# A change to a kernel

A Trainium2 kernel in raw Bass. Each change is traced through the code before it is run; then its result is given, and at the end why.

## The inputs

From the reference program:

~~~python
D_MODEL = 1024
BATCH = 1
SEQ = 256
DEPTH = 2
N_EVEN = (DEPTH + 1) // 2
N_ODD = DEPTH // 2
MLSTM_HEADS = 4
MLSTM_HEAD_DIM = 128
MLSTM_W = MLSTM_HEADS * MLSTM_HEAD_DIM
MLSTM_CHUNK = 128
CONV_K = 4
NSA_HEADS = 8
NSA_GROUPS = 2
NSA_HPG = NSA_HEADS // NSA_GROUPS
NSA_HEAD_DIM = 64
NSA_W = NSA_HEADS * NSA_HEAD_DIM
NSA_KV_W = NSA_GROUPS * NSA_HEAD_DIM
CMP_LEN = 32
CMP_STRIDE = 16
CMP_HIDDEN = 128
SEL_BLOCK = 64
SEL_TOPK = 16
WINDOW = 512
Q_BLOCK = 128
ROPE_THETA = 500000.0
ROPE_DIM = NSA_HEAD_DIM // 4
EVEN_MIX_W = MLSTM_W + NSA_W
MLSTM_SPLITS = (MLSTM_W,) * 5 + (MLSTM_HEADS, MLSTM_HEADS)
NSA_SPLITS = (NSA_W,) + (NSA_KV_W,) * 6 + (3 * NSA_HEADS, NSA_W)
MLSTM_COLS = sum(MLSTM_SPLITS)
NSA_COLS = sum(NSA_SPLITS)
EVEN_IN_COLS = MLSTM_COLS + NSA_COLS
HGRN_HEADS = 8
HGRN_HEAD_DIM = 128
HGRN_W = HGRN_HEADS * HGRN_HEAD_DIM
HGRN_CHUNK = 64
ODD_IN_COLS = 4 * HGRN_W
EPS = 1e-6
NEG = -1e30
DEPTH_2 = 1
N_META = 16
BLOCK = 128
HEAD_DIM = 64
D_FF = 2816
def setup_inputs(seed=0):
    out = dict(first_inputs(seed))
    for name, value in second_inputs(seed + 1).items():
        if name != "x":
            out[name + "_2"] = value
    return out
def setup_inputs(seed=0):
    import zlib
    import numpy as np
    out = dict(_drawn_inputs(seed))
    spreads = {}
    factors = {'mlstm_conv_b': 8.0,
     'mlstm_head_norm': 8.0,
     'nsa_q_norm': 8.0,
     'nsa_k_norm': 8.0,
     'cmp_k_pos': 8.0,
     'cmp_v_pos': 3.322,
     'hgrn_head_norm': 4.989,
     'ffn1_norm_2': 7.26,
     'mix_norm_2': 4.452,
     'rwkv_w_up_2': 4.806,
     'rwkv_k_k_2': 200.0,
     'rwkv_k_a_2': 3.846,
     'rwkv_lnx_w_2': 195.586,
     'rwkv_lnx_b_2': 194.794,
     'ffn2_norm_2': 27.916,
     'final_norm_2': 22.902}
    for name, (base, spread) in spreads.items():
        noise = np.random.default_rng([zlib.crc32(name.encode()), seed]).standard_normal(out[name].shape)
        drawn = base * np.exp(spread * noise) if base else spread * noise
        out[name] = __import__('jax').numpy.asarray(drawn.astype(out[name].dtype))
    for name, factor in factors.items():
        out[name] = (out[name] * factor).astype(out[name].dtype)
    return out
~~~

## The kernel

This version passes the check below. Parts that the changes do not touch are left out, as marked.

~~~python
from contextlib import ExitStack
import numpy as np
import concourse.bass as bass
from concourse import mybir
F32 = mybir.dt.float32
F32R = mybir.dt.float32r
BF16 = mybir.dt.bfloat16
U32 = mybir.dt.uint32
ALU = mybir.AluOpType
ACT = mybir.ActivationFunctionType
AX = mybir.AxisListType
P = 128
# ... lines 13 to 15 left out
TM = 16
# ... lines 17 to 23 left out
SLOTS = 4
LEVELS = (1, 2, 4, 8, 16, 32, 64)
# ... lines 26 to 32 left out
H_UNITS = 32
# ... lines 34 to 39 left out
U_EO = U_E + E_UNITS + C_UNITS
U_H = U_EO + KT
U_HO = U_H + H_UNITS
# ... lines 43 to 48 left out
E_OZ = (23,) + tuple(range(28, 35))
# ... lines 50 to 56 left out
H_F, H_Q, H_Z0, H_IV, H_Z1 = 0, 8, 16, 17, 25
H_OWNER = "v" * 32
# ... lines 59 to 65 stand in the diff
P_Z = {12: 0, 15: 1, 18: 2, 21: 3}
P_VT = {13: 0, 16: 1, 19: 2, 22: 3}
# ... lines 68 to 70 left out
G_HO = G_H + H_UNITS
# ... lines 72 to 85 left out
    at, out = 0, {}
# ... lines 87 to 90 left out
VEC, NVEC = _offsets([
# ... lines 92 to 104 left out
def constants():
# ... lines 106 to 151 left out
    lev = [((row // (2 * b) == col // (2 * b)) & (row % (2 * b) < b) & (col % (2 * b) >= b)) for b in LEVELS]
# ... lines 153 to 162 left out
def pack(i):
# ... lines 164 to 179 left out
    at = [0]
# ... lines 181 to 232 left out
    vec = np.zeros((P, NVEC), np.float32)
# ... lines 234 to 275 left out
    return {"stream": stream, "vec": vec, "row": row, "mat": mat, "cst": constants(),
            "x": np.ascontiguousarray(x_in, np.float32)}
ONCE = {
    "TensorE": (
# ... lines 280 to 290 stand in the diff
    return (0, 1, 2) if b < TM else (0, 1)
def level_count(li, g):
# ... lines 293 to 298 left out
def sums_up_to(tag):
    return sum(SUMMED[n] - 1 for n in NORMS[:NORMS.index(tag) + 1])
def used_by(g):
# ... lines 302 to 306 left out
    for g0, u0, n in ((G_H, U_H, H_UNITS), (G_HO, U_HO, KT),
# ... lines 308 to 313 left out
def program(nc, stream, vec_d, row_d, mat_d, cst_d, x_d, out_d):
    with ExitStack() as ctx:
        def sb(name, shape, dt=F32, at=ctx):
            return at.enter_context(nc.sbuf_tensor(name, shape, dt))
        sems = {}
        def S(name):
            for engine, names in ONCE.items():
                if name in names:
                    name = engine + "_once"
            if name not in sems:
                sems[name] = ctx.enter_context(nc.semaphore(name))
            return sems[name]
        def once(name):
            for names in ONCE.values():
                if name in names:
                    return S(name), names.index(name) + 1
        ring = sb("ring", [P, SLOTS, KT * P])
        whi = sb("whi", [P, SLOTS, KT * P], F32R)
        wlo = sb("wlo", [P, SLOTS, KT * P], F32R)
# ... lines 333 to 338 stand in the diff
        own.close()
        fxH = sb("fxH", [P, KT, TT], F32R)
        fxL = sb("fxL", [P, KT, TT], F32R)
        sq = sb("sq", [P, KT, TT])
        vec = sb("vec", [P, NVEC])
# ... lines 344 to 362 left out
        th = sb("th", [P, 8, T], at=ev)
        flat_sq = sq[:].rearrange("p a b -> p (a b)")[:, 0:8 * T]
        oz = flat_sq.rearrange("p (a b) -> p a b", b=T)
# ... lines 366 to 368 left out
        rs = sb("rs", [P, 6, T], at=ev)
# ... lines 370 to 375 left out
        hm = sb("hm", [P, 4, T], at=ev)
# ... lines 377 to 389 left out
        flat_rs = rs[:].rearrange("p a b -> p (a b)")
# ... lines 391 to 395 left out
        hg = ExitStack()
# ... lines 397 to 399 left out
        hA = sb("hA", [P, 8, 2, P], at=hg)
        fK = sb("fK", [P, 8, T], at=hg)
        fQ = sb("fQ", [P, 8, T], at=hg)
        fZ = mixT[:, :, TM:TT]
        fC = flat_sq
# ... lines 405 to 411 stand in the diff
        ff = ExitStack()
        fH = sb("fH", [P, FT, TT], F32R, at=ff)
# ... lines 414 to 474 left out
            def step(ins, sem=own):
                key = next((e for e, names in ONCE.items() if sem in names), sem)
                n[key] = n.get(key, 0) + 1
                assert key == sem or once(sem)[1] == n[key], sem
                ins.then_inc(S(sem), 1)
                eng.wait_ge(S(sem), n[key])
# ... lines 481 to 483 left out
        def _(sp):
            for k in range(0, KT, 2):
                sp.dma_start(xT[:, k:k + 2, :], x_d[:, k:k + 2, :]).then_inc(S(f"x_in{k // 2}"), 16)
            sp.dma_start(vec[:], vec_d).then_inc(S("early_in"), 16)
            sp.dma_start(cst[:, 0:2 * P], cst_d[:, 0:2 * P]).then_inc(S("early_in"), 16)
            for s in range(SLOTS):
                sp.dma_start(ring[:, s, :], stream[s]).then_inc(S(f"w_ready{s}"), 16)
            sp.dma_start(row[:], row_d.broadcast_to([P, NROW])).then_inc(S("consts_in"), 16)
# ... lines 492 to 495 left out
            with sp.Fori(1, rounds) as it:
                for s in range(SLOTS):
                    sp.wait_ge(S("w_split"), it * SLOTS + (s + 1 - SLOTS))
                    sp.dma_start(ring[:, s, :], stream[it * SLOTS + s]).then_inc(S(f"w_ready{s}"), 16)
            for u in range(rounds * SLOTS, N_UNITS):
                sp.wait_ge(S("w_split"), u - SLOTS + 1)
                sp.dma_start(ring[:, u % SLOTS, :], stream[u]).then_inc(S(f"w_ready{u % SLOTS}"), 16)
# ... lines 503 to 507 left out
        def _(pool):
            def low(s, u):
                pool.wait_ge(S("w_high"), u + 1)
                nc.gpsimd.tensor_tensor(wlo[:, s, :], ring[:, s, :], whi[:, s, :].bitcast(F32),
                                        ALU.subtract).then_inc(S("w_split"), 1)
            def lows(u0, u1):
                r0, r1 = -(-u0 // SLOTS), u1 // SLOTS
                for u in range(u0, r0 * SLOTS):
                    low(u % SLOTS, u)
                if r1 > r0:
                    with pool.Fori(r0, r1) as it:
                        for s in range(SLOTS):
                            low(s, it * SLOTS + s)
                for u in range(r1 * SLOTS, u1):
                    low(u % SLOTS, u)
            def decays(lev):
                b = (LEVELS + (P,))[lev - 1]
                n = 8 * T // (2 * b)
                cv = fC.rearrange("p (n w) -> p n w", w=2 * b)
# ... lines 527 to 538 stand in the diff
                pool.wait_ge(S("sb_out"), 4)
                for i in range(2):
                    nc.gpsimd.tensor_copy(rGI[:, i], one).then_inc(S("r_fill"), 1)
                for li in range(5):
# ... lines 543 to 546 left out
                        pool.wait_ge(S("r_x"), level_count(li - 2, len(groups_at(RW_LEVELS[li - 2])) - 1))
                    m = C("rlev", 6 * 64)[:, (li + 1) * 64:(li + 2) * 64]
# ... lines 549 to 560 stand in the diff
            pool.wait_ge(S("r_u"), 3)
            lows(U_PO, N_UNITS)
        @block.tensor
        def _(pe):
# ... lines 565 to 570 left out
            def weights(u):
                pe.wait_ge(S("w_split"), u + 1)
                return [w[:, u % SLOTS, :].rearrange("p (k n) -> p k n", n=P) for w in (whi, wlo)]
# ... lines 574 to 595 left out
            def token_pair(u, g, ready):
                pe.wait_ge(S("w_split"), u + 2)
# ... lines 598 to 610 left out
            def norm(tag, n):
                i = NORMS.index(tag)
# ... lines 613 to 622 left out
                if tag in ("norm1", "mix"):
                    filler(3)
# ... lines 625 to 631 stand in the diff
                    if j in E_PAIRS:
                        token_pair(even_unit(j), G_E + j, ready)
# ... lines 634 to 659 left out
            def queries_ss():
                pe.wait_ge(*once("nqk_sq"))
# ... lines 662 to 666 left out
            def queries_rot():
# ... lines 668 to 693 left out
            def hidden_rows():
                pe.wait_ge(*once("gelu_ready"))
# ... lines 696 to 699 left out
            def second_layer():
                pe.wait_ge(*once("hx_f"))
# ... lines 702 to 706 left out
            def kc_ss():
                pe.wait_ge(*once("kc_sq"))
                mm(ps[:, 6, 256:256 + NCMP], C("blk"), kct[:, 1, :]).then_inc(S("kc_ss"), 1)
            def kc_rot():
                pe.wait_ge(*once("kc_n"))
                mm(ps[:, 6, 288:288 + NCMP], C("rot"), kct[:, 2, :]).then_inc(S("kc_rot"), 1)
            def forget_sums():
                pe.wait_ge(*once("logf"))
# ... lines 715 to 724 left out
            def mlstm_front(h):
                if h == 0:
                    pe.wait_ge(S("row_max"), 3)
                    pe.wait_ge(S("qk_ready"), 2)
# ... lines 729 to 739 left out
            def mlstm_back(h):
# ... lines 741 to 744 left out
                else:
                    pe.wait_ge(S("mlstm_h"), h)
# ... lines 747 to 752 left out
            def head_squares():
                pe.wait_ge(*once("mh_sq"))
                for h in range(4):
                    m = mm(ps[:, 4 + h, 0:T], C("ones"), rs[:, h, :])
                m.then_inc(S("mh_ss"), 1)
            def compressed_scores():
                pe.wait_ge(*once("kc_ready"))
# ... lines 760 to 766 left out
            def compressed_rows(qt):
                pe.wait_ge(*once("cmp_p"))
# ... lines 769 to 825 left out
            def project_halves():
                for h, half in enumerate(EO_HALVES):
                    for m in range(4):
                        wh, wl = weights(U_EO + 4 * h + m)
                        b = bank(G_EO + m) if h == 0 else (G_EO + m) % MM_BANKS
                        for i in range(2):
                            for n, k in enumerate(half):
# ... lines 833 to 841 stand in the diff
                for j in range(2, H_UNITS):
                    if j in H_PAIRS:
                        token_pair(U_H + j, G_H + j, ready)
                    elif j - 1 not in H_PAIRS:
                        feature_tile(U_H + j, G_H + j, TM, ready)
                    if j in LEVEL_AT:
                        level(LEVEL_AT[j])
            def level(lev):
                q = qkl[:, lev % 2, :].rearrange("p (h t w) -> p h t w", h=8, t=2)
                pe.wait_ge(S("lev_qk"), 2 * lev + 2)
                if lev < 8:
                    for j in range(16):
                        h, tt = j // 2, j % 2
                        key = q[:, h, tt, :] if lev else fK[:, h, tt * P:(tt + 1) * P]
                        query = q[:, h, tt, :] if lev else fQ[:, h, tt * P:(tt + 1) * P]
                        if lev and j % 4 == 0:
                            pe.wait_ge(S("lev_a"), 4 * (lev - 1) + j // 4 + 1)
# ... lines 859 to 868 left out
            def hgrn():
# ... lines 870 to 880 left out
                for j in range(4):
                    if j % 2 == 0:
                        pe.wait_ge(*once(("hg_sq", "hg_sq2")[j // 2]))
# ... lines 884 to 887 left out
            def ffn(tag, u0, g0, first, c0):
                d0 = drained("v", g0 - 1)
                xh, xl = acts(tag)
                def gate_up(it, f4):
                    for j in range(2 * f4, 2 * f4 + 2):
                        pe.wait_ge(S("w_split"), it * 8 + (u0 + j + 1))
# ... lines 894 to 1215 left out
        def _(act):
            step, act_n = in_order(act, "act_step")
            def func(out, in_, f, sem="act_step", **kw):
                step(nc.scalar.activation(out, in_, f, **kw), sem)
            LOG_EXP = "natural_log_exp_and_others"
            EXP_TANH = "exp_and_others"
            def square(tag, k, c0, n):
                if tag in LATE:
                    act.wait_ge(S("resid_x"), LATE.index(tag) * KT + k + 1)
# ... lines 1225 to 1231 left out
            def norm(tag, n):
                act.wait_ge(S("norm_ss"), NORMS.index(tag) + 1)
# ... lines 1234 to 1237 left out
                if tag in ("norm0", "norm1", "mix"):
                    for k in range(KT):
                        act.wait_ge(S("norm_x"), ("norm0", "norm1", "mix").index(tag) * KT + k + 1)
# ... lines 1241 to 1275 left out
            def high(v, it=0):
                act.wait_ge(S(f"w_ready{v % SLOTS}"), it * (8 // SLOTS * 16) + 16 * (v // SLOTS + 1))
                nc.scalar.activation(whi[:, v % SLOTS, :], ring[:, v % SLOTS, :], ACT.Copy).then_inc(S("w_high"), 1)
# ... lines 1279 to 1284 left out
            def drain(g, out, width=T, bias=None, rows=P):
                act.wait_ge(S("w_used"), used_by(g))
                kw = {"bias": bias} if bias is not None else {}
                func(out, ps[0:rows, g % MM_BANKS, 0:width], ACT.Identity, "drained_a", **kw)
            def even_in():
# ... lines 1290 to 1292 left out
                for m, j in enumerate(E_OZ):
                    dst[j] = oz[:, m, :]
# ... lines 1295 to 1301 stand in the diff
                    elif E_OWNER[j] == "a":
                        drain(G_E + j, dst[j], bias=V("ev_b", j))
# ... lines 1304 to 1306 left out
                    if j == 18:
                        act.wait_ge(*once("cmp_sub"))
                        func(pc[:], pc[:], ACT.Exp, "cmp_e")
# ... lines 1310 to 1313 left out
                    if j in ATT_AT:
                        attend(ATT_AT[j])
# ... lines 1316 to 1331 stand in the diff
                r = ps[:, 4:8, 0:T]
                func(r, r, ACT.Ln, scale=1.0 / P, bias=eps[:, 0:1])
                func(r, r, ACT.Exp, "mh_rs", scale=-0.5)
# ... lines 1335 to 1338 left out
            def convolved(j):
# ... lines 1340 to 1342 left out
                func(now, now, ACT.Identity, bias=V("ev_b", j))
                func(qk[:, m, :], now, ACT.Identity, "conv_start", scale=V("conv_w", 4 * m + 3), bias=V("conv_b", m))
            def masks():
# ... lines 1346 to 1349 left out
                func(later_bf[:], C("nge"), ACT.Identity, "masks", scale=-BIG, bias=eps[:, 4:5])
# ... lines 1351 to 1357 left out
            def hidden():
                ahead_of(U_C, C_UNITS)
                func(hx[:, 1, :], ps[0:2 * NCMP, 6, 0:2 * P], ACT.Square)
                func(hx[:, 1, :], hx[:, 1, :], ACT.Identity, "hx_sq", scale=0.044715, bias=eps[0:2 * NCMP, 2:3])
                act.wait_ge(*once("hx_arg"))
                func(hx[:, 2, :], hx[:, 1, :], ACT.Tanh, "hx_th", scale=0.7978845608028654)
            def by_feature():
                act.wait_ge(*once("hx_t"))
                func(hf[:, :, 0:2 * NCMP], ps[:, 6, 320:384].rearrange("p (k n) -> p k n", k=2)[:, :, 0:2 * NCMP], ACT.Copy, "hx_f", scale=0.5)
            def second_layer():
# ... lines 1368 to 1370 left out
                func(kct[:, 1, :], kct[:, 0, :], ACT.Square, "kc_sq")
            def kc_rs():
                act.wait_ge(*once("kc_ss"))
                r = ps[:, 6, 256:256 + NCMP]
                func(r, r, ACT.Ln, scale=1.0 / 64, bias=eps[:, 0:1])
                func(r, r, ACT.Exp, "kc_rs", scale=-0.5)
            def forget_log():
                act.wait_ge(S("fgate"), 2)
# ... lines 1379 to 1388 stand in the diff
                    if m >= 3:
                        act.wait_ge(S("mlstm_h"), m - 2)
                    func(mad[:, (m - 1) % 2, :], ps[:, 7, T:2 * T], ACT.Abs, "mlstm_d")
                if m < 4:
                    act.wait_ge(S("mlstm_s"), m + 1)
                    if m >= 2:
                        act.wait_ge(S("mlstm_st"), m - 1)
                    func(mem[:, m, :], ps[:, 4, 0:T], ACT.Exp, scale=-1.0)
# ... lines 1397 to 1405 stand in the diff
                        t = p - 1 if p <= 4 else 4 + 2 * (p - 5) + turn
                        act.wait_ge(S("att_tr"), t + 1)
# ... lines 1408 to 1410 left out
                if p < 8:
                    nk = P * (p // 4 + 1)
                    act.wait_ge(S("att_max"), p + 1)
                    for g in range(2):
                        for kind in range(2):
                            func(prob[:, p % 2, g, kind * T:kind * T + nk], ps[:, 4 + g, kind * T:kind * T + nk], ACT.Exp, "att_exp",
# ... lines 1417 to 1425 stand in the diff
                    act.wait_ge(S("w_used"), used_by(G_H + j))
                    if j < H_Q:
                        func(now, now, ACT.Tanh, "f_th", scale=0.5, bias=V("fp_b", j))
                    elif j < H_Z0:
                        func(now, now, ACT.Identity, bias=V("qp_b", j - H_Q))
                        func(fQ[:, j - H_Q, :], now, ACT.Tanh, "q_th", scale=0.5)
                    elif j == H_Z0 or j >= H_Z1:
                        m = 0 if j == H_Z0 else j - H_Z1 + 1
                        func(now, now, ACT.Identity, bias=V("z_b", m))
                        func(fZ[:, m, :], now, ACT.Tanh, "z_th", scale=0.5)
                    if j == 9:
                        nc.scalar.preload_act_table_set(LOG_EXP)
                        act.wait_ge(S("f_ready"), 8)
                        func(fF[:], fF[:], ACT.Ln, "f_log")
                        nc.scalar.preload_act_table_set(EXP_TANH)
                    if j in POWERS_AT:
                        powers((POWERS_AT[j],))
# ... lines 1443 to 1450 stand in the diff
                nc.scalar.preload_act_table_set(LOG_EXP)
                meta_high()
                for i in range(2):
                    act.wait_ge(*once(("hg_o", "hg_o2")[i]))
                    func(dif[:, 0, i * 1024:(i + 1) * 1024], ps[:, 4 + 2 * i:6 + 2 * i, :].rearrange("p a b -> p (a b)"), ACT.Square,
                         ("hg_sq", "hg_sq2")[i])
                for i in range(2):
                    act.wait_ge(*once(("hg_ss", "hg_ss2")[i]))
                    r = dif[:, 1, i * 1024:(i + 1) * 1024]
                    func(r, ps[:, 2 * i:2 * i + 2, :].rearrange("p a b -> p (a b)"), ACT.Ln, scale=1.0 / P, bias=eps[:, 0:1])
                    func(r, r, ACT.Exp, ("hg_rs", "hg_rs2")[i], scale=-0.5)
                mix_high("mix_x", KT, range(KT), TM)
            def ffn(u0, g0, first, c0):
                d0 = drained("v", g0 - 1)
                def gate(it, f4):
# ... lines 1466 to 1468 left out
                    nc.scalar.activation(fth[:, f4, c0:TT], ps[:, (g0 + 2 * f4) % MM_BANKS, 0:TT - c0], ACT.Tanh,
# ... lines 1470 to 1610 left out
        def _(dve):
            step, dve_n = in_order(dve, "dve_step")
            def tt(out, a, b, op, sem="dve_step"):
                step(nc.vector.tensor_tensor(out, a, b, op), sem)
            def ts(out, a, s1, s2, op0, op1=None, sem="dve_step"):
                if op1 is None:
                    step(nc.vector.tensor_scalar(out, a, s1, s2, op0), sem)
                else:
                    step(nc.vector.tensor_scalar(out, a, s1, s2, op0, op1), sem)
            def stt(out, a, s, b, op0, op1, sem="dve_step"):
                step(nc.vector.scalar_tensor_tensor(out=out, in0=a, scalar=s, in1=b, op0=op0, op1=op1), sem)
            def add_square(tag, k, n):
                dve.wait_ge(S("norm_sq"), NORMS.index(tag) * KT + k + 1)
                so_far = sq[:, 0, 0:n] if tag == "norm0" else sq_sum(tag, n)
                tt(sq[:, 0, 0:n] if k == SUMMED[tag] - 1 else so_far, so_far, sq[:, k, 0:n], ALU.add, "norm_sum")
            def low(u):
                dve.wait_ge(S("w_high"), u + 1)
                tt(wlo[:, u, :], ring[:, u, :], whi[:, u, :].bitcast(F32), ALU.subtract, "w_split")
            def norm(tag, c0, n, w):
# ... lines 1630 to 1637 left out
                dve.wait_ge(S("norm_rstd"), NORMS.index(tag) + 1)
                split = tag != "final"
                lag = 1 if first else 2
                for j in range(KT + lag):
# ... lines 1642 to 1645 left out
                    if first and j == 1:
                        low(1)
                    if split and j >= lag:
                        k = j - lag
                        dve.wait_ge(S("norm_hi"), i + k + 1)
                        nc.vector.tensor_tensor(aL[:, k, c0:c0 + n], hT[:, k, c0:c0 + n], aH[:, k, c0:c0 + n].bitcast(F32),
                                                ALU.subtract).then_inc(S("norm_h"), 1)
# ... lines 1653 to 1655 left out
            def mix_low(n, k, c0):
                dve.wait_ge(S("mix_hi"), n)
                tt(aL[:, k, c0:TT], mixT[:, k, c0:TT], aH[:, k, c0:TT].bitcast(F32), ALU.subtract, "mix_split")
            def mix_split(k, c0):
                step(nc.vector.tensor_copy(aH[:, k, c0:TT], mixT[:, k, c0:TT]))
                tt(aL[:, k, c0:TT], mixT[:, k, c0:TT], aH[:, k, c0:TT].bitcast(F32), ALU.subtract, "mix_split")
            def setup():
# ... lines 1663 to 1668 stand in the diff
            def drain_pair(g, outs, off):
                dve.wait_ge(S("w_used"), used_by(g + 1))
# ... lines 1671 to 1673 left out
            def convolved(j):
                g, m = G_E + j, j - E_QK
                dve.wait_ge(S("conv_start"), m + 1)
                for tap in range(3):
                    lag = 3 - tap
                    stt(qk[:, m, lag:T], ps[:, g % MM_BANKS, 0:T - lag], V("conv_w", 4 * m + tap), qk[:, m, lag:T], ALU.mult, ALU.add,
# ... lines 1680 to 1686 stand in the diff
                    if j in (E_V, E_V + 2):
                        m = j - E_V
# ... lines 1689 to 1695 left out
                    if j == 27:
                        dve.wait_ge(*once("qk_th"))
                        for m in range(2):
                            stt(qk[:, 4 * m:4 * m + 4, :], th[:, 4 * m:4 * m + 4, :], 1.0, qk[:, 4 * m:4 * m + 4, :], ALU.add, ALU.mult, "qk_ready")
                    if j in ML_AT:
                        mlstm(ML_AT[j])
                    if j == 32:
                        for n in range(4):
                            at = mixT[:, 4 + n, TM:TT]
                            dve.wait_ge(S("mix_hi"), n + 1)
# ... lines 1706 to 1715 stand in the diff
                for h in range(5):
                    if h < 4:
                        stt(now(h), hm[:, h, :], V("mnorm", h), now(h), ALU.mult, ALU.mult, "mix_x")
                    if h >= 1:
                        dve.wait_ge(S("mix_hi"), h + 4)
                        tt(fxL[:, h - 1, TM:TT], now(h - 1), fxH[:, h - 1, TM:TT].bitcast(F32), ALU.subtract, "mix_split")
# ... lines 1722 to 1726 left out
            def forget():
                dve.wait_ge(*once("log1p"))
                stt(gl[:, 3, :], gl[:, 0, :], 0.0, ps[:, 7, 64:72], ALU.min, ALU.subtract, "logf")
            def gate_columns():
                dve.wait_ge(*once("bcum"))
                step(nc.vector.tensor_copy(gl[:, 4, :], ps[:, 4, 0:8]), "gate_cols")
                tt(gl[:, 5, :].rearrange("p (a b) -> p a b", a=2), small[:, :, 0:4], ps[:, 4, 0:8].rearrange("p (a b) -> p a b", a=2),
                   ALU.subtract, "gate_cols")
# ... lines 1735 to 1739 left out
            def normalized():
                for j in range(6):
                    dve.wait_ge(S("nqk_rs"), j // 2 + 1)
                    r = ps[:, (4, 5, 7)[j // 2], (j % 2) * T:(j % 2 + 1) * T]
                    stt(nqk[:, j, :], nqk[:, j, :], V("nqk", j), r, ALU.mult, ALU.mult, "nqk_n")
            def rotated():
# ... lines 1746 to 1750 left out
                for j, b in enumerate((4, 5, 7)):
                    tt(nqk[:, 2 * j:2 * j + 2, :], nqk[:, 2 * j:2 * j + 2, :], two(b), ALU.add, "rope_done")
# ... lines 1753 to 1758 stand in the diff
            def kc_rot():
                tt(kct[:, 3, :], kct[:, 2, :], C("cosc", NCMP), ALU.mult)
                dve.wait_ge(*once("kc_rot"))
                r = ps[:, 6, 288:288 + NCMP]
                tt(r, r, C("sinc", NCMP), ALU.mult)
                tt(kct[:, 3, :], kct[:, 3, :], r, ALU.add, "kc_ready")
            def compress():
                dve.wait_ge(*once("dup_done"))
                for kind in range(2):
                    d = ps[:, 5 + kind, :].rearrange("p (g n j two) -> p two j g n", g=2, n=16, two=2)
                    for a in range(2):
                        at = VEC[("kpos", "vpos")[kind]] + 8 * a
                        for e in range(2):
                            rows = slice(64 * e, 64 * e + 64)
                            pos = vec[rows, at:at + 8].unsqueeze(2).unsqueeze(3).broadcast_to([64, 8, 2, NCMP])
# ... lines 1774 to 1777 left out
            def hidden():
                x = ps[0:2 * NCMP, 6, 0:2 * P]
                dve.wait_ge(*once("hx_sq"))
                tt(hx[:, 1, :], hx[:, 1, :], x, ALU.mult, "hx_arg")
                dve.wait_ge(*once("hx_th"))
# ... lines 1783 to 1795 left out
            def compressed():
# ... lines 1797 to 1803 left out
                dve.wait_ge(*once("gates_th"))
                gates = small[:, :, 8:32]
                ts(gates, gates, 0.5, 0.5, ALU.mult, ALU.add)
                dve.wait_ge(*once("cmp_e"))
# ... lines 1808 to 1833 left out
            def residual(tag, g0, c0, scale=1.0):
                wide = TT if tag in ("ffn1", "mix") else T
                for m in range(KT + 1):
                    if m < KT:
# ... lines 1838 to 1842 left out
                        if tag in LATE:
                            stt(late_tile(m), out, scale, xT[:, m, c0:TT], ALU.mult, ALU.add, "drained_v")
                            step(nc.vector.tensor_copy(xT[:, m, c0:TT], late_tile(m)), "resid_x")
                        else:
                            stt(xT[:, m, c0:TT], out, scale, xT[:, m, c0:TT], ALU.mult, ALU.add, "drained_v")
# ... lines 1848 to 1851 left out
                if tag in LATE:
                    dve.wait_ge(S("norm_rstd"), NORMS.index(tag) + 1)
            def low_half(tag, k):
                high, low = [t[:, k, TM:TT] for t in acts(tag)]
                dve.wait_ge(S("norm_hi"), NORMS.index(tag) * KT + k + 1)
                stt(low, late_tile(k), V(tag, k), high.bitcast(F32), ALU.mult, ALU.subtract, "norm_h")
            def meta_low():
                for k in range(KT):
                    high, low = [t[:, k, 0:TM] for t in acts("ffn1")]
# ... lines 1861 to 1887 stand in the diff
                    if j in H_PAIRS:
                        m = j - H_IV
                        drain_pair(G_H + j, [ivt[:, :, (m + i) * P:(m + i + 1) * P] for i in range(2)], ROW["iv"] + m * P)
                    elif j - 1 not in H_PAIRS:
                        m = 0 if j == H_Z0 else j - H_Z1 + 1
                        twice_gated(G_H + j, fZ[:, m, :], "z_th", m)
# ... lines 1894 to 1899 stand in the diff
            def banks_of(lev):
                for j in range(4):
                    dve.wait_ge(S("lev_s"), 4 * lev + j + 1)
                    out = hA[:, 2 * j:2 * j + 2].rearrange("p h t w -> p (h t w)")
                    src = ps[:, 4 + j, :]
                    if lev == 0:
                        v = lambda ap: ap.rearrange("p (n w) -> p n w", n=4)
                        tt(v(out), v(src), mid(C("ident"), 4), ALU.mult, "lev_a")
                    else:
                        b = LEVELS[lev - 1]
                        v = lambda ap, n: ap.rearrange("p (n m w) -> p n m w", n=n, w=2 * b)[:, :, :, b:]
                        m = v(C("hlev", 7 * P)[:, (lev - 1) * P:lev * P], 1).broadcast_to([P, 4, P // (2 * b), b])
                        step(nc.vector.copy_predicated(v(out, 4), m.bitcast(U32), v(src, 4)), "lev_a")
            def products(lev):
                b = (LEVELS + (P,))[lev - 1]
                view = lambda ap: ap.rearrange("p (n w) -> p n w", w=2 * b)
                d, o = view(dif[:, (lev - 1) % 2, :]), view(qkl[:, lev % 2, :])
                flat = lambda t: view(t[:].rearrange("p a b -> p (a b)"))
                dve.wait_ge(S("lev_e"), 2 * lev)
                if lev >= 3:
                    dve.wait_ge(S("lev_s"), 4 * (lev - 1))
                tt(o[:, :, 0:b], d[:, :, 0:b], flat(fK)[:, :, 0:b], ALU.mult, "lev_qk")
                tt(o[:, :, b:], d[:, :, b:], flat(fQ)[:, :, b:], ALU.mult, "lev_qk")
            def hgrn():
# ... lines 1924 to 1927 left out
                for h in range(KT + 1):
                    at = slice(h * T, (h + 1) * T)
                    if h in (0, 4):
                        dve.wait_ge(*once(("hg_rs", "hg_rs2")[h // 4]))
# ... lines 1932 to 1937 left out
            def ffn(u0, g0, first, c0):
                d0 = drained("v", g0 - 1)
                def pair(it, f4, f):
# ... lines 1941 to 1955 left out
                    nc.vector.tensor_tensor(fL[:, f, c0:TT], prod, fH[:, f, c0:TT].bitcast(F32),
                                            ALU.subtract).then_inc(S("drained_v"), 1)
# ... lines 1958 to 1966 left out
            def mixer_in():
                k = pr[:, 4:8, 1:1 + TT]
                flat = lambda t: t[:].rearrange("p a b -> p (a b)")
                def raw_keys():
                    for j in range(4):
                        ts(pK[:, j, :], k[:, j, :], V("k_k", j), None, ALU.mult, sem="kk_raw" if j == 3 else "dve_step")
# ... lines 1973 to 1978 left out
                def key_lengths():
                    dve.wait_ge(*once("kk_ss"))
                    ts(pT[:], ps[:, 4:8, 0:TT], 1e-24, None, ALU.max, sem="kk_n2")
# ... lines 1982 to 2146 left out
~~~

## The check

Each version is built for the chip and then run in the instruction-level simulator with its race detector on. The run must end, and the outputs must be finite and agree with the reference within bounds. A version can fail by a data race, a semaphore race, a deadlock, NaN or inf, wrong values, a read of memory that it has not written, or a refusal by the build. The simulator fills memory that was never written with NaN and refuses most reads of bytes that still belong to an earlier tile. The race detector takes semaphore waits and drains, with what follows from them, as order. Queue order serves between TensorE's matmuls and transposes, except in the row-tile case below; on another engine it does not order a compute instruction's write after an earlier compute instruction's read, whatever the distance. It also counts as data races, when nothing orders them, two engines on one PSUM bank and 32-partition quadrant, reads included; two matmuls from different row tiles of one tiling mode into one bank and quadrant; and two Pool instructions in which different Q7 cores both read or both write the same 16 partitions, the cores being counted from each operand's start partition. A wait on an engine's compute instruction covers its earlier compute instructions. Most reads of SBUF or PSUM bytes last written under another tensor's name are refused, padding included.

## Change 1, to the kernel above

~~~diff
--- before.py
+++ after.py
@@ -59,7 +59,9 @@
 H_PAIRS = (17, 19, 21, 23)
 LEVEL_AT = {18: 0, 20: 1, 22: 2, 24: 3, 26: 4, 27: 5, 29: 6, 30: 7, 31: 8}
 POWERS_AT = {16: 0, 18: 1, 20: 2, 22: 3, 24: 4, 26: 5, 27: 6, 28: 7}
-DECAYS_AT = {20: 1, 21: 2, 23: 3, 25: 4, 27: 5, 28: 6, 30: 7, 31: 8}
+DECAYS_AT = {20: 1, 21: 2, 23: 3, 25: 4, 27: 5, 28: 6, 30: 7}
+V_LOW_AT = {10: 13, 14: 17, 18: 21, 20: 23, 22: 25, 24: 27, 26: 29, 27: 31}
+V_LOWS = tuple(V_LOW_AT.values())
 P_RWKV = [12, 13, 4, 5, 6, 7, 0, 1, 2, 3] + [None] * 12 + [8, 9, 10, 11]
 P_STICK = [None] * 10 + [(n, j) for j in range(4) for n in "qkv"] + [None] * 4
 P_OWNER = "".join("a" if t is None else "v" for t in P_RWKV)
@@ -280,11 +282,11 @@
         "small_t", "bcum", "gate_rows", "dup_done", "nqk_ss", "nqk_rot", "hx_t", "w2_done", "kc_ss", "kc_rot",
         "cmp_s", "mh_ss", "hg_o", "hg_o2", "hg_ss", "hg_ss2", "lora_w", "lora_a", "kk_ss", "bonus", "g_out"),
     "ScalarE": (
-        "log1p", "nqk_sq", "hx_sq", "hx_th", "hx_f", "kc_sq", "gates_th", "nz_th", "kc_rs", "cmp_e", "qk_th",
-        "mh_sq", "oz_th", "mh_rs", "lb_th", "f_log", "hg_sq", "hg_sq2", "hg_rs", "hg_rs2",
+        "log1p", "nqk_sq", "hx_sq", "hx_th", "hx_f", "kc_sq", "kc_rs", "gates_th", "nz_th", "lb_th", "cmp_e", "qk_th",
+        "mh_sq", "mh_rs", "f_log", "hg_sq", "hg_sq2", "hg_rs", "hg_rs2",
         "lora_th", "g_th", "decay_th", "a_th", "kk_sq", "kk_rs", "e_c", "e_cx", "e_nc", ),
     "VectorE": (
-        "logf", "hx_arg", "gelu_ready", "kc_n", "kc_ready", "cmp_sub", "cmp_p", "lb_arg", "f_scan",
+        "lb_arg", "logf", "hx_arg", "gelu_ready", "kc_n", "kc_ready", "cmp_sub", "cmp_p", "f_scan",
         "kk_raw", "kk_n2", "cum", "cum_x", "bonus_in", "g_in", "bonus_out"),
 }
 def groups_at(b):
@@ -333,6 +335,7 @@
         aH = sb("aH", [P, KT, TT], F32R)
         aL = sb("aL", [P, KT, TT], F32R)
         xT = sb("xT", [P, KT, TT])
+        lbs = sb("lbs", [P, 6, 8])
         own = ExitStack()
         hT = sb("hT", [P, KT, TT], at=own)
         mixT = sb("mixT", [P, KT, TT], at=own)
@@ -405,7 +408,6 @@
         ivt = sb("ivt", [P, 2, D], at=hg)
         dif = sb("dif", [P, 2, 8 * T], at=hg)
         qkl = sb("qkl", [P, 2, 8 * T], at=hg)
-        lbs = sb("lbs", [P, 6, 8], at=hg)
         hX = sb("hX", [P, 8, P], at=hg)
         hg.close()
         b1.close()
@@ -527,12 +529,7 @@
                 d = dif[:, (lev - 1) % 2, :].rearrange("p (n w) -> p n w", w=2 * b)
                 if lev >= 3:
                     pool.wait_ge(S("lev_qk"), 2 * lev - 2)
-                if lev < 8:
-                    nc.gpsimd.tensor_tensor(d, cv, cv[:, :, b - 1:b].broadcast_to([P, n, 2 * b]), ALU.subtract).then_inc(S("lev_d"), 1)
-                else:
-                    nc.gpsimd.tensor_tensor(d[:, :, 0:b], cv[:, :, 0:b], cv[:, :, b - 1:b].broadcast_to([P, n, b]),
-                                            ALU.subtract).then_inc(S("lev_d"), 1)
-                    nc.gpsimd.tensor_copy(d[:, :, b:], cv[:, :, b:]).then_inc(S("lev_d"), 1)
+                nc.gpsimd.tensor_tensor(d, cv, cv[:, :, b - 1:b].broadcast_to([P, n, 2 * b]), ALU.subtract).then_inc(S("lev_d"), 1)
             def inverse_starts():
                 one = C("istack", 64).unsqueeze(1).broadcast_to([P, 17, 64])
                 pool.wait_ge(S("bk_ready"), 2)
@@ -549,12 +546,17 @@
                     nc.gpsimd.tensor_tensor(rN[:, li % 2], rN0[:], m.unsqueeze(1).broadcast_to([P, 17, 64]),
                                             ALU.mult).then_inc(S("r_n"), 1)
             pool.wait_ge(S("w_split"), 2)
-            lows(2, U_H + 20)
-            pool.wait_ge(*once("f_scan"))
-            for j in range(20, H_UNITS):
+            lows(2, U_H + V_LOWS[0])
+            for j in range(V_LOWS[0], H_UNITS):
+                if j == 20:
+                    pool.wait_ge(*once("f_scan"))
                 if j in DECAYS_AT:
                     decays(DECAYS_AT[j])
-                low((U_H + j) % SLOTS, U_H + j)
+                if j in V_LOWS:
+                    pool.wait_ge(S("w_split_v"), V_LOWS.index(j) + 1)
+                    pool.sem_inc(S("w_split"), 1)
+                else:
+                    low((U_H + j) % SLOTS, U_H + j)
             lows(U_HO, U_HO + SLOTS)
             lows(U_HO + SLOTS, U_PO)
             inverse_starts()
@@ -625,7 +627,7 @@
             def even_in():
                 ready = ("norm_h", 0)
                 between = {4: (small_columns,), 6: (forget_sums,), 8: (gate_rows, doubled), 10: (queries_ss, compress),
-                           11: (queries_rot,), 12: (hidden_rows,), 13: (second_layer,), 14: (kc_ss,), 16: (kc_rot,),
+                           11: (queries_rot,), 12: (hidden_rows,), 13: (second_layer,), 14: (kc_ss,), 15: (kc_rot,),
                            18: (compressed_scores,)}
                 feature_pair(U_E, G_E, TM, ready)
                 for j in range(2, E_UNITS):
@@ -833,9 +835,9 @@
                                 pe.wait_ge(S("mix_split"), 4 * h + n + 1)
                                 last = mm3(ps[:, b, i * T:(i + 1) * T], wh[:, 4 * i + n, :], wl[:, 4 * i + n, :],
                                            fxH[:, k, TM:TT], fxL[:, k, TM:TT], h == 0 and i == 0 and n == 0, h == 1 and n == 3)
+                            if h == 0 and m == 1 and i == 0:
+                                head_squares()
                         last.then_inc(S("w_used"), 1)
-                        if h == 0 and m == 0:
-                            head_squares()
             def hgrn_in():
                 ready = ("norm_h", KT)
                 feature_pair(U_H, G_H, TM, ready)
@@ -1295,7 +1297,7 @@
                 for j in range(4):
                     dst[E_NZ + j] = nz[:, j, :]
                 between = {3: (masks,), 5: (forget_log,), 8: (queries_sq,), 10: (queries_rs, hidden), 12: (by_feature,),
-                           13: (second_layer,), 14: (gates, kc_rs)}
+                           13: (second_layer, log_table), 14: (kc_rs, gates)}
                 for j in range(E_UNITS):
                     if E_QK <= j < E_QK + 8:
                         convolved(j)
@@ -1316,16 +1318,19 @@
                     if j == 25:
                         act.wait_ge(S("drained_v"), drained("v", G_E + E_QK + 7))
                         func(th[:], qk[:], ACT.Tanh, "qk_th", scale=0.5)
-                        nc.scalar.preload_act_table_set(LOG_EXP)
                     if j in ML_AT:
                         mlstm(ML_AT[j])
+                    if j >= 33:
+                        act.wait_ge(S("qk_ready"), 2)
+                        m0, m1 = ((0, 7), (7, 8))[j - 33]
+                        func(th[:, m0:m1, :], oz[:, m0:m1, :], ACT.Tanh, "oz_th", scale=0.5)
                     if j == 31:
                         act.wait_ge(S("att_o"), 8)
                         for n in range(4):
                             func(fxH[:, 4 + n, TM:TT], mixT[:, 4 + n, TM:TT], ACT.Copy, "mix_hi")
             def memory_out():
-                act.wait_ge(S("qk_ready"), 2)
-                func(th[:], oz[:], ACT.Tanh, "oz_th", scale=0.5)
+                act.wait_ge(S("mlstm_h"), 4)
+                func(rs[:, 0:4, :], hm[:], ACT.Square, "mh_sq")
                 nc.scalar.preload_act_table_set(LOG_EXP)
                 ahead(U_EO)
                 act.wait_ge(*once("mh_ss"))
@@ -1379,10 +1384,14 @@
                 func(gl[:, 1, :], gl[:, 0, :], ACT.Abs)
                 func(gl[:, 1, :], gl[:, 1, :], ACT.Exp, scale=-1.0)
                 func(ps[:, 7, 64:72], gl[:, 1, :], ACT.Ln, "log1p", bias=eps[:, 2:3])
+            def log_table():
+                nc.scalar.preload_act_table_set(LOG_EXP)
             def gates():
+                nc.scalar.preload_act_table_set(EXP_TANH)
                 func(small[:, :, 8:32], small[:, :, 8:32], ACT.Tanh, "gates_th", scale=0.5)
                 func(th[:, 0:4, :], nz[:], ACT.Tanh, "nz_th", scale=0.5)
-                nc.scalar.preload_act_table_set(LOG_EXP)
+                act.wait_ge(*once("lb_arg"))
+                func(lbs[:, 0, :], lbs[:, 0, :], ACT.Tanh, "lb_th", scale=0.5)
             def mlstm(m):
                 if m >= 1:
                     act.wait_ge(S("mlstm_o"), m)
@@ -1397,9 +1406,6 @@
                     func(mE[:, m % 2, 0:T], ps[:, 5, 0:T], ACT.Exp, scale=-1.0, bias=gl[:, 5, m:m + 1])
                     func(mE[:, m % 2, T:T + P], ps[:, 5, T:T + P], ACT.Exp, "mlstm_e", scale=-1.0,
                          bias=gl[:, 5, 4 + m:5 + m])
-                else:
-                    act.wait_ge(S("mlstm_h"), 4)
-                    func(rs[:, 0:4, :], hm[:], ACT.Square, "mh_sq")
             def attend(p):
                 if p >= 1:
                     for turn in range(1 if p <= 4 else 2):
@@ -1417,9 +1423,7 @@
                                  bias=pst[:, p % 2, 0, 2 * g + kind:2 * g + kind + 1],
                                  accum_out=pst[:, p % 2, 1, 2 * g + kind:2 * g + kind + 1])
             def hgrn_in():
-                act.wait_ge(*once("lb_arg"))
                 nc.scalar.preload_act_table_set(EXP_TANH)
-                func(lbs[:, 0, :], lbs[:, 0, :], ACT.Tanh, "lb_th", scale=0.5)
                 for j in range(H_UNITS):
                     now = ps[:, (G_H + j) % MM_BANKS, 0:T]
                     ahead(U_H + j)
@@ -1443,8 +1447,15 @@
             def powers(levels):
                 for lev in levels:
                     b = (LEVELS + (P,))[lev]
-                    act.wait_ge(S("lev_d"), lev + (1 if lev < 7 else 2))
                     d = dif[:, lev % 2, :].rearrange("p (n w) -> p n w", w=2 * b)
+                    if lev == 7:
+                        cv = fC.rearrange("p (n w) -> p n w", w=2 * b)
+                        act.wait_ge(S("lev_qk"), 2 * lev)
+                        for n in range(8):
+                            func(d[:, n, 0:b], cv[:, n, 0:b], ACT.Exp, "lev_e" if n == 7 else "act_step", scale=-1.0, bias=cv[:, n, b - 1:b])
+                        func(d[:, :, b:], cv[:, :, b:], ACT.Exp, "lev_e")
+                        continue
+                    act.wait_ge(S("lev_d"), lev + 1)
                     func(d[:, :, 0:b], d[:, :, 0:b], ACT.Exp, "lev_e", scale=-1.0)
                     func(d[:, :, b:], d[:, :, b:], ACT.Exp, "lev_e")
             def hgrn():
@@ -1663,6 +1674,7 @@
                 for j, v in enumerate((EPS, LNX_EPS, 1.0, 10 * float(np.log(2.0)), -BIG)):
                     step(nc.vector.memset(eps[:, j:j + 1], v), "setup")
             def scaled_vectors():
+                tt(lbs[:, 0, :], vec[:, VEC["lb0"]:VEC["lb0"] + 8], vec[:, VEC["lb1"]:VEC["lb1"] + 8], ALU.subtract, "lb_arg")
                 for name, n, f in (("w0", 8, 0.5), ("mnorm", 4, 0.25), ("hnorm", 8, 0.5), ("nqk", 4, 0.125), ("fp_b", 8, 0.5)):
                     ts(vec[:, VEC[name]:VEC[name] + n], vec[:, VEC[name]:VEC[name] + n], f, None, ALU.mult, sem="setup")
                 ts(vec[:, VEC["nmu"]:VEC["nmu"] + 14], vec[:, VEC["mu"]:VEC["mu"] + 14], -1.0, 1.0, ALU.mult, ALU.add, sem="setup")
@@ -1680,7 +1692,7 @@
                         "drained_v" if tap == 2 else "dve_step")
             def even_in():
                 between = {4: (small_columns,), 5: (forget,), 6: (gate_columns,), 8: (gate_maxima, compress), 10: (normalized, hidden),
-                           11: (rotated,), 15: (kc_n, gated), 16: (kc_rot,), 18: (compressed,)}
+                           11: (rotated,), 14: (kc_n,), 15: (kc_rot,), 16: (gated,), 17: (forget_bounds,), 18: (compressed,)}
                 for j in range(E_UNITS):
                     if j == E_VSW:
                         drain_pair(G_E + E_VSW, [vsw[:, 0], vsw[:, 1]], ROW["vs"])
@@ -1706,10 +1718,10 @@
                             tt(fxL[:, 4 + n, TM:TT], at, fxH[:, 4 + n, TM:TT].bitcast(F32), ALU.subtract, "mix_split")
                 dve.sem_inc(S("mix_x"), 4)
                 dve_n["mix_x"] = 4
+                dve.wait_ge(S("oz_th"), 2)
+                stt(oz[:, 4:8, :], th[:, 4:8, :], 1.0, oz[:, 4:8, :], ALU.add, ALU.mult)
                 dve.wait_ge(*once("mh_sq"))
-                dve.wait_ge(*once("oz_th"))
                 stt(hm[:], th[:, 0:4, :], 1.0, hm[:], ALU.add, ALU.mult)
-                stt(oz[:, 4:8, :], th[:, 4:8, :], 1.0, oz[:, 4:8, :], ALU.add, ALU.mult)
                 tt(hm[:], hm[:], oz[:, 4:8, :], ALU.mult)
                 dve.wait_ge(*once("mh_rs"))
                 now = lambda h: ps[:, 4 + h, 0:T]
@@ -1753,6 +1765,13 @@
             def gated():
                 dve.wait_ge(*once("nz_th"))
                 stt(nz[:], th[:, 0:4, :], 1.0, nz[:], ALU.add, ALU.mult)
+            def forget_bounds():
+                lb = lambda j: lbs[:, j, :]
+                dve.wait_ge(*once("lb_th"))
+                ts(lb(1), lb(0), -0.25, 0.25, ALU.mult, ALU.add)
+                ts(lb(2), lb(1), -1.0, 1.0, ALU.mult, ALU.add)
+                ts(lb(3), lb(1), 0.5, None, ALU.mult)
+                ts(lb(4), lb(1), -0.5, None, ALU.mult)
             def kc_n():
                 dve.wait_ge(*once("kc_rs"))
                 stt(kct[:, 2, :], kct[:, 0, :], V("kcn"), ps[:, 6, 256:256 + NCMP], ALU.mult, ALU.mult, "kc_n")
@@ -1861,27 +1880,22 @@
                     dve.wait_ge(S("meta_hi"), k + 1)
                     stt(low, xT[:, k, 0:TM], V("ffn1", k), high.bitcast(F32), ALU.mult, ALU.subtract, "meta_lo")
             def hgrn_in():
-                lb = lambda j: lbs[:, j, :]
-                l0, l1 = vec[:, VEC["lb0"]:VEC["lb0"] + 8], vec[:, VEC["lb1"]:VEC["lb1"] + 8]
-                tt(lb(0), l0, l1, ALU.subtract, "lb_arg")
-                dve.wait_ge(*once("lb_th"))
-                ts(lb(1), lb(0), -0.25, 0.25, ALU.mult, ALU.add)
-                ts(lb(2), lb(1), -1.0, 1.0, ALU.mult, ALU.add)
-                ts(lb(3), lb(1), 0.5, None, ALU.mult)
-                ts(lb(4), lb(1), -0.5, None, ALU.mult)
-                step(nc.vector.memset(dif[:, 0, :], 1.0))
-                step(nc.vector.memset(dif[:, 0, :].rearrange("p (n w) -> p n w", w=P)[:, :, 0:1], 0.0))
                 for j in range(8):
                     now = ps[:, (G_H + j) % MM_BANKS, 0:T]
                     dve.wait_ge(S("f_th"), j + 1)
                     ts(fF[:, j, :], now, lbs[:, 1, j:j + 1], lbs[:, 2, j:j + 1], ALU.mult, ALU.add, "f_ready")
                     ts(fK[:, j, :], now, lbs[:, 4, j:j + 1], lbs[:, 3, j:j + 1], ALU.mult, ALU.add, "drained_v")
                 for m in range(8):
+                    if m == 0:
+                        step(nc.vector.memset(dif[:, 0, :], 1.0))
+                        step(nc.vector.memset(dif[:, 0, :].rearrange("p (n w) -> p n w", w=P)[:, :, 0:1], 0.0))
                     twice_gated(G_H + H_Q + m, fQ[:, m, :], "q_th", m)
                     if m == 3:
                         dve.wait_ge(*once("f_log"))
                         step(nc.vector.tensor_tensor_scan(fC, dif[:, 0, :], fF[:].rearrange("p a b -> p (a b)"),
                                                           0.0, ALU.mult, ALU.add), "f_scan")
+                    if H_Q + m in V_LOW_AT:
+                        low_of_unit(V_LOW_AT[H_Q + m])
                 dve.sem_inc(S("lev_qk"), 2)
                 dve_n["lev_qk"] = 2
                 for j in range(H_Z0, H_UNITS):
@@ -1894,6 +1908,12 @@
                     if j in LEVEL_AT and LEVEL_AT[j] < 8:
                         products(LEVEL_AT[j] + 1)
                         banks_of(LEVEL_AT[j])
+                    if j in V_LOW_AT:
+                        low_of_unit(V_LOW_AT[j])
+            def low_of_unit(j):
+                u = U_H + j
+                dve.wait_ge(S("w_high"), u + 1)
+                tt(wlo[:, u % SLOTS, :], ring[:, u % SLOTS, :], whi[:, u % SLOTS, :].bitcast(F32), ALU.subtract, "w_split_v")
             def twice_gated(g, out, ready, m):
                 dve.wait_ge(S(ready), m + 1)
                 stt(out, out, 1.0, ps[:, g % MM_BANKS, 0:T], ALU.add, ALU.mult, "drained_v")
~~~

### Trace

1. Hunks in order.
- Tables: `DECAYS_AT` loses level 8; `V_LOW_AT`/`V_LOWS` name H units 13, 17, 21, 23, 25, 27, 29, 31.
- Tables in `ONCE`: ScalarE drops `oz_th` and moves `kc_rs`, `lb_th`; VectorE moves `lb_arg` first.
- `lbs` (192 bytes per partition) moves from `hg` to the outer scope.
- Pool `decays`: the level-8 branch goes. Pool H loop: eight `low` calls become a wait on `w_split_v` plus `pool.sem_inc(w_split)`.
- PE: `kc_rot` moves from 16 to 15; `head_squares` moves inside m=1 of `project_halves`.
- ACT: `oz_th` at j=33, 34; `mh_sq` into `memory_out`; table loads moved; `lb_th` into `gates`; `powers(7)` reads `fC` itself.
- DVE: `lb_arg` in `scaled_vectors`; `kc_n`, `gated`, `forget_bounds` re-timed; the `oz` product before `mh_sq`; `dif` memsets later; `low_of_unit` added.

2. Shared `ONCE` counters: do they follow program order? ACT gives `log1p` (5), `nqk_sq` (8), `hx_sq`, `hx_th` (10), `hx_f` (12), `kc_sq` (13), `kc_rs`, `gates_th`, `nz_th`, `lb_th` (14), `cmp_e` (18), `qk_th` (25), `mh_sq`, `mh_rs`, then `f_log` (H 9). This is the new tuple. DVE gives `lb_arg`, `logf` (5), `hx_arg`, `gelu_ready` (10), `kc_n` (14), `kc_ready` (15), `cmp_sub`, `cmp_p` (18), `f_scan`. This matches if `scaled_vectors` runs before j=5. Its call is left out, but it scales `nqk`, used at j=10.

3. `lbs`. Row 0 is written by `lb_arg`, ACT waits for it and applies Tanh, and `forget_bounds` waits `lb_th` and fills rows 1 to 4. `hgrn_in` reads rows 1 to 4 on the same engine, and each producing `step` waits its own semaphore. `lb0` and `lb1` are not among the scaled names. Every read is of bytes written under `lbs`. Growth is 192 bytes; the total cannot be formed.

4. Compressed keys. ACT 13 gives `kc_sq`, PE 14 `kc_ss`, ACT 14 `kc_rs`, DVE 14 `kc_n`, PE 15 `kc_rot`, DVE 15 `kc_ready`, PE 18 scores. No edge points backwards. Bank 6 passes PE to ACT to DVE to PE to DVE, each behind a wait. Could `qk_th` overwrite `th[:, 0:4]` before `gated` (DVE 16) has read it? ACT at j=18 waits `cmp_sub`, issued by `compressed` at DVE 18 after `gated`, so no.

5. `oz_th`. `E_OZ` is 23, 28..34, so at j=33 tiles 0..6 exist and at j=34 tile 7. The ACT ranges are (0,7) and (7,8). `qk_ready >= 2` covers DVE's reads of the old `th`. `oz_th` now has its own semaphore, reaching 2, and DVE waits for 2. The product into `oz[:, 4:8]` does not touch `hm`; `hm` is overwritten only after `mh_sq`, which follows the Square that reads it.

6. `head_squares`. Can PE stop in m=1 for ever? ACT issues `mh_sq` before `ahead(U_EO)`, waiting only `mlstm_h >= 4`, which needs no U_EO matmul. The weights of U_EO+1 also come from ACT, which does not depend on that PE wait. It writes banks 4 to 7, while the open group is in bank `b` below `MM_BANKS`; its `m` is local, and `last` is set again by i=1. The old last users of banks 4 to 7 finish no later than before relative to `mh_sq`, which is now later on ACT. No hang.

7. `powers(7)`. b=128, w=256, n=8. Old values: exp(-(c - c_b)) and exp(c). New: `scale=-1.0, bias=cv[:, n, b-1:b]`, the same value, and exp(c). The bias is [P,1] fp32 in SBUF, legal. Buffer index 7%2=1 equals old (8-1)%2=1. It waits `lev_qk >= 14`, the value the old Pool level 8 used; that follows `products(6)`, the last reader of `dif[:, 1]`. `fC` is ordered by the earlier `lev_d` waits behind Pool's `f_scan` wait. `lev_e` rises by 2, at n=7 and the final call, reaching 16 for `products(8)`. `lev_d` ends at 7, and `powers(6)` asks 7.

8. `dif` memsets. They run at m=0, before the scan at m=3, on the same engine with self-waits. DVE first waits `f_th`, later than the removed `lb_th` place. The ACT wait for `lb_arg` is gone from `hgrn_in`, but ACT's first bank access there still waits `w_used` of an H unit, which waits `norm_h` from DVE.

9. Offloaded lows, cycle check. Formerly ACT at H 16 blocked in `powers(0)` until Pool reached j=20, and `high` had run through unit 20: the lookahead is 4.
- First: DVE at m=2 (unit 10) waits high(13), given by `ahead(U_H+9)`; Pool then forwards 13. Unit 17 comes from DVE at 14, high(17) from `ahead(13)`. Pool reaches j=20, `f_scan` follows m=3, and `decays(1)` frees ACT at 16.
- Middle: ACT 22, `powers(3)`, needs `decays(4)` at Pool 25; Pool 23 needs DVE low(23) at j=20, whose high came at `ahead(19)`; low(24) needs high(24) from `ahead(20)`. `lev_qk >= 6` comes from `products(2)` at DVE 20, needing `lev_e` 4 from ACT 18.
- Last: ACT 27, `powers(6)`, needs `decays(7)` at Pool 30; Pool 29 needs DVE low(29) at j=26, high from `ahead(25)`; `lev_qk >= 12` comes from `products(5)` at DVE 26. DVE 27 then waits high(31) from `ahead(27)`. ACT 28 waits `lev_qk` 14, made by `products(6)` at DVE 27 before its low(31). No cycle.

10. Memory of the offloaded lows. DVE writes `wlo[:, u % SLOTS, :]` after `w_high >= u+1`, the same guard as Pool's `low`. PE reads after `w_split`, raised by Pool after `w_split_v`, so DVE to Pool to PE is a chain. SP refills `ring` behind the same `w_split`. Operands are the shapes used by DVE's `low(u)`, all starting at partition 0.

11. Could `pool.sem_inc(w_split)` for unit 13 overtake low(12), still running on Pool? `low` has no self-wait, and `w_split_v >= 1` says nothing of low(12). If it did, PE's wait for unit 12 would be met early. The Trainium skill says an increment on a trailing sequencer instruction can fire while the earlier engine instruction is in flight. The check's order, however, says a wait on an engine's compute instruction covers its earlier compute instructions; with `sem_inc` counted as Pool's instruction, low(12) is covered, and both increments come from one engine in program order. On timing, high(12) comes one ACT tile before high(13), and DVE's own subtraction comes in between. The suspicion remains open as to how `sem_inc` is modelled, which no printed line settles.

12. Weighing. Values, counts and progress agree in every hunk. The riskiest new access is PE's read of `wlo` for units such as 12, just before a forwarded unit; it closes by `pool.wait_ge(S("w_split_v"), V_LOWS.index(j) + 1)` followed by the in-order Pool increment, under the check's stated cover of earlier instructions. If that cover does not extend to `sem_inc`, a semaphore race is the first failure. A pass is the likelier forecast.

Verdict before the run: it passes the check (chance of passing: 66 in 100).

### Result

The version failed with a semaphore race.

~~~text
SemaphoreRace: Pool (I-155) increments semaphore 110:w_split from 60 to 61 and is not ordered after SP (I-12270)'s wait for it >= 59, which can be met by Pool (I-147) (incremented it to 59) and also by this update: on hardware the wait may pass after either.
~~~

## Trying a fix

Step 11 found this fault: `pool.sem_inc(S("w_split"), 1)` is likely I-155, raising 60 to 61, with no order after earlier `low` completions such as I-147's 59, which SP awaits. Pool must await the preceding `w_split` count before every forwarded increment; one line covers all eight.

~~~diff
--- before.py
+++ after.py
@@ -555,4 +555,5 @@
                 if j in V_LOWS:
                     pool.wait_ge(S("w_split_v"), V_LOWS.index(j) + 1)
+                    pool.wait_ge(S("w_split"), U_H + j)
                     pool.sem_inc(S("w_split"), 1)
                 else:
~~~

Units before `U_H + j` supply exactly `U_H + j` increments, so the new wait puts each forwarded increment after every increment that an earlier wait counts. Those increments come from subtractions already issued, so it adds no cycle and takes no space. The next `low` still follows the forward in Pool's order. A second fault elsewhere in this wide change, hidden by the first stop, is the main remaining risk. Chance of passing: 82 in 100.

The patched version passed the check.

The run bears out that the added wait on `w_split` removes the reported race; the patched version was not run on a chip. The lines that set the value of `U_H` are left out: the count of 61 fits the forward of H unit 13 if `U_H` is 47, and I-147's 59 is then the `low` of H unit 11. The patch cures the fault and keeps the offloaded lows. It gives up Pool's freedom to forward a unit while its own earlier subtraction is still running. No other printed place needs mending. The re-timed hunks passed together and were not tested one by one.

## Why change 1 failed

The deciding rule is that an increment outside a `wait_ge`'s count is safe when ordered after that wait or after the increments it counted; the forwarded increment here was ordered after neither. The Trainium skill's PSUM page says a standalone sequencer increment follows dispatch, not completion. Before the change every printed Pool increment of `w_split` rode on its subtraction. On a chip, SP may refill a `ring` slot still being read, or PE may read an unfinished `wlo`.

The trace in hindsight. Step 11 asked the right question and cited the right rule, then answered it with "with `sem_inc` counted as Pool's instruction, low(12) is covered". The check's sentence covers a wait on an engine's instruction; the added line is a separate semaphore operation, and the one wait before it names `w_split_v`. "Both increments come from one engine in program order" treats issue order as completion order, and "high(12) comes one ACT tile before high(13)" is timing, not an order. The step also said that no printed line settles how `sem_inc` is modelled, though the check says that it takes semaphore waits and drains as order, and the diff gives `sem_inc` no wait on `w_split`; `low` in that loop needs none, since its `.then_inc` is on a compute instruction of Pool, and a wait on one covers Pool's earlier compute instructions.

Step 10 asked about PE's reads and said SP refills `ring` "behind the same `w_split`", without testing whether a count still meant that many finished units. Step 12 rested the pass on step 11, while naming the semaphore race as the alternative. Step 9's lookahead of 4 leans on the unprinted body of `ahead`; the patched version keeps that schedule.

To carry over. When a standalone increment is put on a counted semaphore, check for each wait that does not count it that it is ordered after that wait or after the increments that the wait counts; waiting for the work it forwards need not give either order.
